# A change to a kernel

A Trainium2 kernel in raw Bass. Each change is traced through the code before it is run; then its result is given, and at the end why.

## The inputs

From the reference program:

~~~python
D_MODEL = 1024
BATCH = 1
SEQ = 256
DEPTH = 2
N_META = 16
BLOCK = 128
WINDOW = 128
RET_HEADS = 8
RET_QK_DIM = D_MODEL // 16
RET_V_DIM = D_MODEL // 8
ATT_Q_HEADS = 8
ATT_KV_HEADS = 2
ATT_GROUP = ATT_Q_HEADS // ATT_KV_HEADS
ATT_HEAD_DIM = D_MODEL // 16
ROPE_DIM = ATT_HEAD_DIM // 4
ROPE_THETA = 500000.0
XPOS_THETA = 10000.0
D_FF = 4 * D_MODEL
EPS = 1e-6
NEG_INF = -1e30
RET_QK = RET_HEADS * RET_QK_DIM
RET_V = RET_HEADS * RET_V_DIM
ATT_Q = ATT_Q_HEADS * ATT_HEAD_DIM
ATT_KV = ATT_KV_HEADS * ATT_HEAD_DIM
SPLITS = (RET_QK, RET_QK, RET_V, RET_V, ATT_Q, ATT_KV, ATT_KV, D_MODEL, D_MODEL)
D_IN = sum(SPLITS)
DEPTH_2 = 1
HEAD_DIM = 64
N_HEADS = D_MODEL // HEAD_DIM
N_HEADS_SB = N_HEADS // 2
N_HEADS_DIL = N_HEADS - N_HEADS_SB
D_SB = N_HEADS_SB * HEAD_DIM
D_DIL = N_HEADS_DIL * HEAD_DIM
DIL_PATTERNS = ((128, 1), (512, 4), (2048, 16))
N_BUCKETS = 32
MAX_DISTANCE = 2048
N_EXPERTS = 16
N_GROUPS = 4
EXPERTS_PER_GROUP = N_EXPERTS // N_GROUPS
def setup_inputs(seed=0):
    out = dict(first_inputs(seed))
    for name, value in second_inputs(seed + 1).items():
        if name != "x":
            out[name + "_2"] = value
    return out
def setup_inputs(seed=0):
    import zlib
    import numpy as np
    out = dict(_drawn_inputs(seed))
    spreads = {}
    factors = {'attn_sink': 8.0, 'g_sb_2': 4.657, 'g_dil_2': 4.711, 'ln2_b_2': 2.721, 'b_router_2': 6.099}
    for name, (base, spread) in spreads.items():
        noise = np.random.default_rng([zlib.crc32(name.encode()), seed]).standard_normal(out[name].shape)
        drawn = base * np.exp(spread * noise) if base else spread * noise
        out[name] = __import__('jax').numpy.asarray(drawn.astype(out[name].dtype))
    for name, factor in factors.items():
        out[name] = (out[name] * factor).astype(out[name].dtype)
    return out
~~~

## The kernel

This version passes the check below. Parts that the changes do not touch are left out, as marked.

~~~python
from contextlib import ExitStack
import concourse.bass as bass
from concourse import mybir
F32 = mybir.dt.float32
F32R = mybir.dt.float32r
ALU = mybir.AluOpType
ACT = mybir.ActivationFunctionType
AX = mybir.AxisListType
D = 1024
SEQ = 256
META = 16
TOK = SEQ + META
LAYERS = 2
KT = D // 128
PAIRS = 4
D_FF = 4 * D
FF_HALVES = 2
FF_BLOCKS = D_FF // 128 // FF_HALVES
EXPERTS = 16
TILES = [(0, 128), (128, 128), (256, TOK - 256)]
SPAN = 2 * TOK
ALPHA = 2.0 ** 0.25
RMS_EPS, HEAD_EPS, LN_EPS = 1e-6, 1e-6, 1e-5
NEG = -1e30
SLOTS = 4
G_GATE, G_SIG, G_RET, G_ATT = 0, 2, 6, 10
G_RETO, G_ATTO, G_MIX, G_FF = 12, 14, 15, 17
G_HALF = 8
G_LAYER = 33
G_QKV = LAYERS * G_LAYER
G_OUT = G_QKV + 6
G_EXP = G_OUT + 2
G_END = G_EXP + 6 * EXPERTS
GROUPS = G_END + 2
RAW = 6
A_GATE, A_SIG, A_RET, A_ATT, A_RETO, A_ATTO, A_MIX, A_FF = 0, 4, 12, 20, 23, 27, 31, 35
A_HALF = 12
A_LAYER = 59
A_QKV = LAYERS * A_LAYER
A_OUT = A_QKV + 12
A_EXP = A_OUT + 4
C_GAIN, C_DECAY, C_SINK, C_LAYER = 0, 32, 48, 56
C_LN, C_GHEAD, C_BROUTER, C_SECOND = 0, 32, 40, 56
LN_SETS = 6
def load_exp_ln(nc, act):
    act.add_instruction(mybir.InstLoadActFuncSet(
        name=nc.get_next_instruction_name(), engine=mybir.EngineType.Activation,
        act_func_set_id=LN_SETS, ins=[], outs=[]))
def build_program(nc, weights, h_in, layer_par, second_par, rope, toeplitz, att_mask, squares,
                  stick, bias_map, bias_add, rel_bias, w_router, tie_order, lanes, ln_rows, out):
    with ExitStack() as ctx:
        def sb(name, shape, dt=F32):
            return ctx.enter_context(nc.sbuf_tensor(name, shape, dt))
        def sem(name):
            return ctx.enter_context(nc.semaphore(name))
# ... lines 56 to 65 left out
        q_att = sb("q_att", [128, PAIRS, TOK])
        raw_qk = sb("raw_qk", [128, 2, TOK])
        raw_v = sb("raw_v", [128, 2, TOK])
        q_rot = sb("q_rot", [128, TOK])
        k_rot = sb("k_rot", [128, TOK])
# ... lines 71 to 74 left out
        decay = probs[:, 0:2 * SPAN].rearrange("p (j n) -> p j n", j=2)
# ... lines 76 to 93 left out
        def two_tiles(t):
            axes = "p a n -> p (a n)"
            return t[:, :, :].rearrange(axes)[:, 0:2 * 384].rearrange("p (j n) -> p j n", j=2)
# ... lines 97 to 114 left out
        bias_dram = nc.dram_tensor("bias_dram", (8, 512), F32).ap()
        PERM_R, PERM_A, CENTER, IDENT, ONES_D, ONES_HEAD, ONES_HALF, AFTER, ALL_ONES, FLIP = range(10)
        banks = ctx.enter_context(nc.psum_tensor("banks", [128, 8, 512], F32))
        lin = [banks[:, i, :] for i in range(2)]
        ps = [banks[:, 2 + i, :] for i in range(6)]
        def flat(t):
            return t[:, :, :].rearrange("p a n -> p (a n)")
        ROW = D
        tok_hi, tok_lo = flat(f_hi)[:, 0:2 * ROW], flat(f_lo)[:, 0:2 * ROW]
        out_hi, out_lo = flat(f_hi)[:, 2 * ROW:3 * ROW], flat(f_lo)[:, 2 * ROW:3 * ROW]
        PAIR = 2 * 128
# ... lines 126 to 147 left out
        acc_free = [sem("acc_free0"), sem("acc_free1")]
# ... lines 149 to 160 left out
        gates_ready = sem("gates_ready")
        ret_raw, perm_done, ret_rot = sem("ret_raw"), sem("perm_done"), sem("ret_rot")
        v_turned, v_ready = sem("v_turned"), sem("v_ready")
        decay_arg, decay_ready = sem("decay_arg"), sem("decay_ready")
        scores, decayed = sem("scores"), sem("decayed")
        head_out, squared, var_done, head_rs = sem("head_out"), sem("squared"), sem("var_done"), sem("head_rs")
        y_ready, y_hi, y_lo = sem("y_ready"), sem("y_hi"), sem("y_lo")
        a_raw, a_perm, a_rot, a_vt, a_v = sem("a_raw"), sem("a_perm"), sem("a_rot"), sem("a_vt"), sem("a_v")
        a_stage, a_qperm, a_qrot = sem("a_stage"), sem("a_qperm"), sem("a_qrot")
        a_scores, a_max, a_exp, a_prob, a_pt, a_ptc, a_o, a_hi, a_lo = [
            sem("a_" + n) for n in ("scores", "max", "exp", "prob", "pt", "ptc", "o", "hi", "lo")]
# ... lines 172 to 204 left out
        N_CONST = 12
        TURNS, TAKES = (17, 19, 21, 22), (19, 21, 22, 23)
        block = ctx.enter_context(nc.Block())
        def at(t, i, n=TOK, p=slice(0, 128), c0=0):
            if type(i) is int:
                return t[p, i, c0:c0 + n]
            return t[p, bass.ds(i, 1), c0:c0 + n].rearrange("p a n -> p (a n)")
        def col(t, i):
            return t[:, bass.ds(i, 1)] if type(i) is not int else t[:, i:i + 1]
        @block.sync
        def _(sp):
            sp.dma_start(h[:, :, :], h_in).then_inc(h_in_s, 16)
            for dst, src in ((par, layer_par), (par2, second_par), (rope_t, rope), (dist, toeplitz),
                             (mask, att_mask), (sq, squares), (tri, stick), (bmap, bias_map),
                             (badd, bias_add), (relb, rel_bias), (wr, w_router), (early, tie_order)):
                sp.dma_start(dst[tuple(slice(None) for _ in dst.shape)], src).then_inc(consts, 16)
            with sp.Fori(0, G_EXP) as g:
                for s in range(SLOTS):
# ... lines 223 to 235 left out
            def stream(p):
                with sp.Fori(0, (G_END - G_EXP) * SLOTS // RAW) as g:
                    for i in range(RAW):
                        sp.wait_ge(split_ready, g * RAW + (first + p * (G_END - G_EXP) * SLOTS + i + SLOTS + 1))
                        sp.dma_start(raw_x[i], weights[bass.ds(g * RAW + (first + RAW + i), 1)]
                                     .rearrange("a p m -> p (a m)")).then_inc(landed_x[i], 16)
# ... lines 242 to 265 left out
        def _(pe):
            def chunk_mm(g, s, bank, rhs, kts, n, first=True, last=True, lhs_k=0, done=True, split_k=None):
# ... lines 268 to 280 left out
                return mm
            def chunk(g, s, bank, a, rhs, kts, n, first=True, last=True, split_k=None):
                pe.wait_ge(split_ready, g * SLOTS + (s + 1 + SLOTS))
                if first:
                    pe.wait_ge(acc_free[bank], a + 1)
                chunk_mm(g, s, bank, rhs, kts, n, first, last, split_k=split_k)
            def group(g, a, rhs, n, split_k=None):
                for s in range(SLOTS):
                    chunk(g, s, s % 2, a + s // 2, rhs, range(KT), n, split_k=split_k if s == 0 else None)
            def pre_norm(l, which):
                for k in range(KT):
                    pe.wait_ge(norm_sq, (l * 2 + which) * KT + (k + 1))
                    mm = pe.matmul(ps[0][:, 0:TOK], sq[:, ONES_D, :], wide[:, k, :], start=k == 0, stop=k == KT - 1)
                mm.then_inc(norm_bc, 1)
            def post_norm(l, which):
                pe.wait_ge(norm_sum, l * 2 + (which + 1))
                pe.matmul(ps[0][:, 0:TOK], sq[:, ONES_D, :], row_sum[:, 0:TOK], start=True, stop=True)\
                    .then_inc(norm_bc, 1)
            X = (x_hi, x_lo)
            FF = (f_hi, f_lo)
# ... lines 301 to 303 left out
            with pe.Fori(0, LAYERS) as l:
                G = l * G_LAYER
                A = l * A_LAYER
                pre_norm(l, 0)
                with pe.Fori(0, 2) as i:
                    group(G + G_GATE + i, A + A_GATE + i * 2, X, TOK, (u_lo, l * 2 * KT))
                with pe.Fori(0, 4) as i:
                    group(G + G_SIG + i, A + A_SIG + i * 2, X, TOK)
                with pe.Fori(0, PAIRS) as i:
                    u = l * PAIRS + i
                    group(G + G_RET + i, A + A_RET + i * 2, X, TOK)
                    for j in range(2):
                        pe.wait_ge(ret_raw, u * 4 + j + 1)
                        pe.matmul(ps[j][:, 0:TOK], sq[:, PERM_R, :], raw_qk[:, j, :],
                                  start=True, stop=True).then_inc(perm_done, 1)
                    for j in range(2):
                        pe.wait_ge(ret_raw, u * 4 + j + 3)
                        for t, (t0, tn) in enumerate(TILES):
                            mm = pe.matmul(ps[2 + j][0:tn, t * 128:(t + 1) * 128], raw_v[:, j, t0:t0 + tn],
                                           sq[:, CENTER, :], start=True, stop=True)
                        mm.then_inc(v_turned, 1)
                    pe.wait_ge(ret_rot, u * 2 + 2)
                    bank = [[0, 1, 4], [5, 2, 3]]
                    for j in range(2):
                        p = slice(64 * j, 64 * j + 64)
# ... lines 329 to 331 left out
                            mm = pe.matmul(ps[bank[j][t]][0:tn, 0:TOK], k_rot[p, t0:t0 + tn], q_rot[p, :],
                                           start=True, stop=True)
                        mm.then_inc(scores, 1)
                    for j in range(2):
                        pe.wait_ge(decayed, u * 2 + j + 1)
                        for t, (t0, tn) in enumerate(TILES):
                            mm = pe.matmul(ps[bank[j][0]][:, 0:TOK], v_tok[0:tn, j, t, :], prob_t[0:tn, j, t, :],
                                           start=t == 0, stop=t == 2)
                        mm.then_inc(head_out, 1)
                    for j in range(2):
                        pe.wait_ge(squared, u * 2 + j + 1)
                        pe.matmul(ps[bank[j][1]][:, 0:TOK], sq[:, ONES_HEAD, :], head_sq[:, j, :],
                                  start=True, stop=True).then_inc(var_done, 1)
                for s in range(SLOTS):
                    chunk(G + G_ATT, s, s % 2, A + A_ATT + s // 2, X, range(KT), TOK)
                for s in range(2):
                    chunk(G + G_ATT + 1, s, s % 2, A + A_ATT + 2, X, range(KT), TOK)
                for s in range(2, SLOTS):
                    pe.drain()
                    pe.wait_ge(split_ready, (G + G_ATT + 1) * SLOTS + (s + 1 + SLOTS))
                    pe.sem_inc(chunk_done, 1)
                pe.wait_ge(a_raw, l * 2 + 1)
                pe.matmul(ps[0][:, 0:TOK], sq[:, PERM_A, :], raw_qk[:, 1, :], start=True, stop=True)\
                    .then_inc(a_perm, 1)
                pe.wait_ge(a_raw, l * 2 + 2)
                for t, (t0, tn) in enumerate(TILES):
                    mm = pe.matmul(ps[2][0:tn, t * 128:(t + 1) * 128], raw_v[:, 0, t0:t0 + tn],
                                   sq[:, IDENT, :], start=True, stop=True)
                mm.then_inc(a_vt, 1)
                def reto_chunk(i, s):
                    pe.wait_ge(y_lo, (l + 1) * 2 * PAIRS)
                    chunk(G + G_RETO + i, s, s % 2, A + A_RETO + i * 2 + s // 2, FF, range(KT), TOK)
                with pe.Fori(0, PAIRS // 2) as i:
                    for q in range(2):
                        u = l * PAIRS + i * 2 + q
                        pe.wait_ge(a_rot, l + 1)
                        pe.wait_ge(a_v, l + 1)
                        pe.wait_ge(a_stage, u + 1)
                        pe.matmul(ps[0][:, 0:TOK], sq[:, PERM_A, :], raw_qk[:, 0, :], start=True, stop=True)\
# ... lines 371 to 387 left out
                        for j in range(2):
# ... lines 389 to 393 left out
                            mm.then_inc(a_o, 1)
                pe.wait_ge(a_lo, (l + 1) * 2 * PAIRS)
                for s in range(SLOTS):
                    pe.wait_ge(split_ready, (G + G_ATTO) * SLOTS + (s + 1 + SLOTS))
                    for b in range(2):
                        pe.wait_ge(acc_free[b], A + A_ATTO + s + 1)
                        chunk_mm(0, s, b, FF, range(8, 12), TOK, lhs_k=4 * b, done=b == 1)
                with pe.Fori(0, 2) as i:
# ... lines 402 to 416 left out
            def stage_values(u, kind):
                pe.wait_ge(s_stage, u * 2 + (kind + 1))
                for t in range(2):
                    mm = pe.matmul(ps[2 + kind][:, t * 128:(t + 1) * 128],
                                   raw_v[:, kind, t * 128:(t + 1) * 128], sq[:, IDENT, :], start=True, stop=True)
                mm.then_inc(s_vt, 1)
            def head_output(u, kind, ready, weights_t):
                pe.wait_ge(s_v, u * 2 + (kind + 1))
                for j in range(2):
                    p = slice(64 * j, 64 * j + 64)
                    pe.wait_ge(ready, u * 2 + (j + 1))
                    pe.matmul(ps[4 - kind][p, 0:SEQ], v_tok[:, kind, 0, p], weights_t[:, j, 0:SEQ],
                              start=True, stop=False)
                    mm = pe.matmul(ps[4 - kind][p, 128:SEQ], v_tok[:, kind, 1, p], weights_t[:, j, SEQ:384],
                                   start=False, stop=True)
                mm.then_inc(s_o, 1)
            with pe.Fori(0, PAIRS) as u:
# ... lines 434 to 450 left out
                for j in range(2):
                    pe.wait_ge(s_L, u * 2 + j + 1)
                    L = log_rest[:, j, :]
# ... lines 454 to 457 left out
                for j in range(2):
                    pe.wait_ge(d_prob, u * 2 + j + 1)
                    P = dil_flat[:, j, :]
# ... lines 461 to 472 left out
            def layer_norm(k):
                pe.wait_ge(ln_s1, k + 1)
                pe.matmul(ps[0][:, 0:SEQ], sq[:, ONES_D, :], row_sum[:, 0:SEQ], start=True, stop=True)\
                    .then_inc(ln_mean, 1)
                pe.wait_ge(ln_s2, k + 1)
                pe.matmul(ps[1][:, 0:SEQ], sq[:, ONES_D, :], row_sum[:, 0:SEQ], start=True, stop=True)\
                    .then_inc(ln_var, 1)
# ... lines 480 to 515 left out
            def gather(j):
                src = (tok_hi, tok_lo)[j // 2]
                for i in range(KT // 2):
                    k = i + KT // 2 * (j % 2)
                    for t in range(2):
                        mm = pe.matmul(two_banks[0][:, i * PAIR:(i + 1) * PAIR],
                                       src[:, t * ROW + k * 128:t * ROW + (k + 1) * 128], sel[t],
                                       start=t == 0, stop=t == 1)
                mm.then_inc(gathered, 1)
            def scatter():
                for t in range(2):
                    for src in (out_lo, out_hi):
                        for b in range(2):
                            mm = pe.matmul(banks[:, 4 + 2 * t + b, :], sel_t[t],
                                           src[:, b * 512:(b + 1) * 512], start=False, stop=False,
                                           skip_group_check=True)
                mm.then_inc(scattered, 1)
            def experts(p):
# ... lines 534 to 539 left out
                with pe.Fori(0, EXPERTS // 2) as pair:
                    for q in range(2):
                        E = pair * 2 + (q + EXPERTS * p)
                        def rows(n, hi, lo, x0, dst):
                            s, k = n % SLOTS, n % KT
                            pe.wait_ge(split_ready,
                                       (pair * 12 + (base + 6 * q + n // SLOTS)) * SLOTS + (s + 1 + SLOTS))
                            wh, wl = [w[:, s, :, :].rearrange("p k m -> p (k m)") for w in (w_hi, w_lo)]
                            steps = [(lo, wh), (hi, wl), (hi, wh)]
                            for i, (x, w) in enumerate(steps):
                                for b in range(2):
                                    mm = pe.matmul(banks[:, 2 * dst + b, :], x[:, k, x0:x0 + 128],
                                                   w[:, b * 512:(b + 1) * 512],
                                                   start=k == 0 and i == 0, stop=k == KT - 1 and i == 2)
                            mm.then_inc(chunk_done, 1)
# ... lines 555 to 576 left out
                        for n in range(16, 24):
                            if n == 16 and q == 0:
                                pe.wait_ge(slot_gate_s, pair + (EXPERTS // 2 * p + 1))
                            if n in (16, 20):
                                pe.wait_ge(hid_lo, E * 2 + (1 if n == 16 else 2))
                            rows(n, slot_h_hi, slot_h_lo, 0, q)
                            if q == 1 and n in TURNS:
# ... lines 584 to 603 left out
        def _(act):
            A_ = nc.scalar.activation
            def split(g, s):
                act.wait_ge(landed[s], (g + 1) * 16)
                act.wait_ge(chunk_done, g * SLOTS + (s + 1))
                A_(w_hi[:, s, :, :], raw[:, s, :, :], ACT.Copy).then_inc(hi_ready, 1)
            def ahead(g, s):
                split(g + (s + 2) // SLOTS, (s + 2) % SLOTS)
            def product(g, s):
                act.wait_ge(chunk_done, g * SLOTS + (s + 1 + SLOTS))
            def power_half(dst, src, scale, bias):
                A_(dst, src, ACT.Ln, scale=scale, bias=bias)
                act.drain()
                return A_(dst, dst, ACT.Exp, scale=-0.5)
            def evac(g, s, dst, func=ACT.Copy, scale=1.0):
                product(g, s)
                return A_(dst, lin[s % 2][:, 0:TOK], func, scale=scale)
            def squares(w):
                for k in range(KT):
                    act.wait_ge(h_ready, w * KT + (k + 1))
                    A_(wide[:, k, :], h[:, k, :], ACT.Square).then_inc(norm_sq, 1)
# ... lines 625 to 627 left out
            with act.Fori(0, LAYERS) as l:
                G = l * G_LAYER
                load_exp_ln(nc, act)
                act.wait_ge(lay_ready, l + 1)
                A_(decay_rate[:, :], lay[:, C_DECAY:C_DECAY + 16], ACT.Exp).then_inc(rate_ready, 1)
                squares(l * 2)
                act.wait_ge(norm_bc, l * 4 + 1)
# ... lines 635 to 639 left out
                with act.Fori(0, 2) as i:
                    for s in range(SLOTS):
                        ahead(G + G_GATE + i, s)
                        evac(G + G_GATE + i, s, at(gates, i * 4 + s), ACT.Silu).then_inc(acc_free[s % 2], 1)
                with act.Fori(0, 4) as i:
                    for s in range(SLOTS):
                        ahead(G + G_SIG + i, s)
                        evac(G + G_SIG + i, s, at(gates, i * 4 + (s + KT)), ACT.Sigmoid).then_inc(acc_free[s % 2], 1)
                act.drain().then_inc(gates_ready, 1)
                load_exp_ln(nc, act)
                with act.Fori(0, PAIRS) as i:
                    u = l * PAIRS + i
                    g = G + G_RET + i
                    for j in range(2):
                        act.wait_ge(decay_arg, u * 2 + j + 1)
                        A_(decay[:, j, :], decay[:, j, :], ACT.Exp, scale=-1.0).then_inc(decay_ready, 1)
                    for s in range(SLOTS):
                        ahead(g, s)
                        product(g, s)
                        dst = raw_qk[:, s, :] if s < 2 else raw_v[:, s - 2, :]
                        A_(dst, lin[s % 2][:, 0:TOK], ACT.Copy).then_inc(ret_raw, 1)
                        act.drain().then_inc(acc_free[s % 2], 1)
                    for j in range(2):
                        act.wait_ge(v_turned, u * 2 + j + 1)
                        A_(v_tok[:, j, 0:2, :], ps[2 + j][:, 0:256].rearrange("p (t n) -> p t n", t=2), ACT.Copy)
                        A_(v_tok[0:16, j, 2, :], ps[2 + j][0:16, 256:384], ACT.Copy).then_inc(v_ready, 1)
                    for j in range(2):
                        act.wait_ge(head_out, u * 2 + j + 1)
                        A_(head_sq[:, j, :], ps[(0, 5)[j]][:, 0:TOK], ACT.Square).then_inc(squared, 1)
                    for j in range(2):
                        act.wait_ge(var_done, u * 2 + j + 1)
                        power_half(head_rstd[:, j, :], ps[(1, 2)[j]][:, 0:TOK], 1.0, eps[:, 0:1]).then_inc(head_rs, 1)
                    for j in range(2):
                        act.wait_ge(y_ready, u * 2 + j + 1)
                        A_(at(f_hi, i * 2 + j), head_y[:, j, :], ACT.Copy).then_inc(y_hi, 1)
                for s in range(SLOTS):
                    g = G + G_ATT
                    ahead(g, s)
                    product(g, s)
                    if s < 2:
                        dst = raw_qk[:, 1, :] if s == 0 else raw_v[:, 0, :]
                        A_(dst, lin[s % 2][:, 0:TOK], ACT.Copy).then_inc(a_raw, 1)
                        act.drain().then_inc(acc_free[s % 2], 1)
                    else:
                        A_(q_att[:, s - 2, :], lin[s % 2][:, 0:TOK], ACT.Copy).then_inc(acc_free[s % 2], 1)
                for s in range(SLOTS):
                    g = G + G_ATT + 1
                    ahead(g, s)
                    if s < 2:
                        product(g, s)
                        A_(q_att[:, s + 2, :], lin[s % 2][:, 0:TOK], ACT.Copy).then_inc(acc_free[s % 2], 1)
                act.wait_ge(a_vt, l + 1)
                A_(v_tok[:, 0, 0:2, :], ps[2][:, 0:256].rearrange("p (t n) -> p t n", t=2), ACT.Copy)
                A_(v_tok[0:16, 0, 2, :], ps[2][0:16, 256:384], ACT.Copy).then_inc(a_v, 1)
                act.drain()
                with act.Fori(0, PAIRS // 2) as i:
                    for q in range(2):
                        u = l * PAIRS + i * 2 + q
                        A_(raw_qk[:, 0, :], at(q_att, i * 2 + q), ACT.Copy).then_inc(a_stage, 1)
                        for j in range(2):
                            act.wait_ge(a_max, u * 2 + j + 1)
# ... lines 701 to 724 left out
                with act.Fori(0, 2) as i:
                    for s in range(SLOTS):
                        ahead(G + G_MIX + i, s)
                        if s == 0:
                            act.wait_ge(m_lo, (l + 1) * KT)
                        evac(G + G_MIX + i, s, at(wide, i * 4 + s)).then_inc(acc_free[s % 2], 1)
                        act.drain().then_inc(mix_ready, 1)
                act.wait_ge(norm_bc, l * 4 + 2)
# ... lines 733 to 753 left out
            with act.Fori(0, 6) as i:
                for s in range(SLOTS):
                    ahead(i + G_QKV, s)
                    product(i + G_QKV, s)
                    A_(at(gates, i * 4 + s, SEQ), lin[s % 2][:, 0:SEQ], ACT.Copy).then_inc(acc_free[s % 2], 1)
            act.drain()
            with act.Fori(0, PAIRS) as u:
# ... lines 761 to 779 left out
                for j in range(2):
                    act.wait_ge(d_max, u * 2 + j + 1)
                    P = dil_flat[:, j, :]
# ... lines 783 to 804 left out
            def layer_norm(k):
                act.wait_ge(ln_c, k + 1)
                A_(gates[:, 0:KT, 0:SEQ], wide[:, :, 0:SEQ], ACT.Square).then_inc(ln_sq, 1)
                act.wait_ge(ln_var, k + 1)
                power_half(rstd[:, 0:SEQ], ps[1][:, 0:SEQ], 1.0, eps[:, 1:2]).then_inc(ln_rs, 1)
# ... lines 810 to 820 left out
            def experts(p):
                base = G_EXP + p * (G_END - G_EXP)
                def take_x(j, P):
                    act.wait_ge(gathered, P * 4 + (j + 1))
                    dst = (slot_x_hi, slot_x_lo)[j // 2].rearrange("p k n -> p (k n)")
                    A_(dst[:, ROW * (j % 2):ROW * (j % 2) + ROW], two_banks[0], ACT.Copy).then_inc(x_got, 1)
                for j in range(4):
                    take_x(j, 9 * p)
                def ahead_x(pair, q, n):
                    m = 24 * q + n + 2
                    s = m % SLOTS
                    act.wait_ge(landed_x[m % RAW], (pair * 8 + (64 * p + m // RAW + 1)) * 16)
                    act.wait_ge(chunk_done, (pair * 12 + (base + m // SLOTS)) * SLOTS + (s + 1))
                    A_(w_hi[:, s, :, :].rearrange("p k m -> p (k m)"), raw_x[m % RAW], ACT.Copy).then_inc(hi_ready, 1)
                with act.Fori(0, EXPERTS // 2) as pair:
                    for q in range(2):
                        E = pair * 2 + (q + EXPERTS * p)
# ... lines 838 to 864 left out
        def _(dve):
            TT, TS, STT = nc.vector.tensor_tensor, nc.vector.tensor_scalar, nc.vector.scalar_tensor_tensor
            def split(g, s):
                dve.wait_ge(hi_ready, g * SLOTS + (s + 1))
                TT(w_lo[:, s, :, :], raw[:, s, :, :], w_hi[:, s, :, :], ALU.subtract).then_inc(split_ready, 1)
            def ahead(g, s):
                split(g + (s + 2) // SLOTS, (s + 2) % SLOTS)
            def product(g, s):
                dve.wait_ge(chunk_done, g * SLOTS + (s + 1 + SLOTS))
            def scaled_input(w, which, gain):
                dve.wait_ge(norm_rstd, w + 1)
                def lower(k):
                    dve.wait_ge(u_hi, which * KT + k + 1)
                    TT(x_lo[:, k, :], wide[:, k, :], x_hi[:, k, :], ALU.subtract).then_inc(u_lo, 1)
# ... lines 879 to 886 left out
            def add_square(v, b):
                TT(head_sq[:, b, :], v, v, ALU.mult)
                dve.drain()
                TT(row_sum[:, :], row_sum[:, :], head_sq[:, b, :], ALU.add)
            def add_normed(w, gain):
                dve.drain().then_inc(norm_sum, 1)
                dve.wait_ge(norm_rstd, w + 1)
                for k0 in (0, KT // 2):
                    ks = range(k0, k0 + KT // 2)
                    for k in ks:
                        STT(wide[:, k, :], wide[:, k, :], lay[:, gain + k:gain + k + 1], rstd[:, :],
                            ALU.mult, ALU.mult)
                    dve.drain()
                    for k in ks:
                        TT(h[:, k, :], h[:, k, :], wide[:, k, :], ALU.add).then_inc(h_ready, 1)
                dve.drain()
            def rope(dst, raw_in, turned, tab):
                TT(head_sq[:, 0, :], raw_in, rope_t[:, tab, :], ALU.mult)
                TT(head_sq[:, 1, :], turned, rope_t[:, tab + 1, :], ALU.mult)
                dve.drain()
                return TT(dst, head_sq[:, 0, :], head_sq[:, 1, :], ALU.add)
# ... lines 908 to 911 left out
            dve.sem_inc(split_ready, SLOTS)
            dve.sem_inc(acc_free[0], 1)
            dve.sem_inc(acc_free[1], 1)
            dve.wait_ge(h_in_s, 16)
            dve.wait_ge(consts, 16 * N_CONST)
            dve.sem_inc(h_ready, KT)
            dve.wait_ge(bmm_s, 1)
# ... lines 919 to 921 left out
            with dve.Fori(0, LAYERS) as l:
                G = l * G_LAYER
# ... lines 924 to 926 left out
                with dve.Fori(0, 6) as i:
                    for s in range(SLOTS):
                        ahead(G + G_GATE + i, s)
                with dve.Fori(0, PAIRS) as i:
                    dve.wait_ge(gates_ready, l + 1)
                    dve.wait_ge(rate_ready, l + 1)
                    u = l * PAIRS + i
                    g = G + G_RET + i
                    for j in range(2):
                        TS(decay[:, j, :], dist[:, 0, :], col(decay_rate, i * 2 + j), None, ALU.mult)
                    dve.drain()
                    for j in range(2):
                        STT(decay[:, j, :], dist[:, 1, :], col(decay_rate, i * 2 + (8 + j)), decay[:, j, :],
                            ALU.mult, ALU.add).then_inc(decay_arg, 1)
                    ahead(g, 0)
                    ahead(g, 1)
                    ahead(g, 2)
                    for j in range(2):
                        dve.wait_ge(perm_done, u * 2 + j + 1)
                        rope((q_rot, k_rot)[j][:, :], raw_qk[:, j, :], ps[j][:, 0:TOK], 2 * j).then_inc(ret_rot, 1)
                        dve.drain()
                        if j == 0:
                            ahead(g, 3)
                    for j in range(2):
                        dve.wait_ge(scores, u * 2 + j + 1)
                        dve.wait_ge(decay_ready, u * 2 + j + 1)
                        for t, (t0, tn) in enumerate(TILES):
                            TT(prob_t[0:tn, j, t, :], ps[((0, 1, 4), (5, 2, 3))[j][t]][0:tn, 0:TOK],
                               decay[0:tn, j, 256 - t0:256 - t0 + TOK], ALU.mult)
                        dve.drain().then_inc(decayed, 1)
                    for j in range(2):
                        dve.wait_ge(head_rs, u * 2 + j + 1)
                        TT(head_y[:, j, :], ps[(0, 5)[j]][:, 0:TOK], head_rstd[:, j, :], ALU.mult)
                    dve.drain()
                    for j in range(2):
                        TT(head_y[:, j, :], head_y[:, j, :], at(gates, i * 2 + j), ALU.mult)
                    dve.drain().then_inc(y_ready, 2)
                    for j in range(2):
                        dve.wait_ge(y_hi, u * 2 + j + 1)
                        TT(at(f_lo, i * 2 + j), head_y[:, j, :], at(f_hi, i * 2 + j), ALU.subtract)
                    dve.drain().then_inc(y_lo, 2)
                for s in range(SLOTS):
                    ahead(G + G_ATT, s)
                for s in range(SLOTS):
                    ahead(G + G_ATT + 1, s)
                dve.wait_ge(a_perm, l + 1)
                rope(k_rot[:, :], raw_qk[:, 1, :], ps[0][:, 0:TOK], 6).then_inc(a_rot, 1)
                dve.drain()
                def reto(i, s):
                    ahead(G + G_RETO + i, s)
                    product(G + G_RETO + i, s)
                    TT(at(wide, i * 4 + s), lin[s % 2][:, 0:TOK], at(gates, i * 4 + (s + KT)), ALU.mult)\
                        .then_inc(acc_free[s % 2], 1)
                with dve.Fori(0, PAIRS // 2) as i:
                    for q in range(2):
                        u = l * PAIRS + i * 2 + q
                        dve.wait_ge(a_qperm, u + 1)
                        rope(q_rot[:, :], raw_qk[:, 0, :], ps[0][:, 0:TOK], 4).then_inc(a_qrot, 1)
                        dve.drain()
                        for j in range(2):
# ... lines 987 to 1012 left out
                def mix_lower(ks):
                    for k in ks:
                        dve.wait_ge(m_hi, l * KT + k + 1)
                        TT(x_lo[:, k, :], wide[:, k, :], x_hi[:, k, :], ALU.subtract).then_inc(m_lo, 1)
                    dve.drain()
                for s in range(SLOTS):
                    ahead(G + G_ATTO, s)
                    product(G + G_ATTO, s)
                    for b in range(2):
                        TT(head_y[:, b, :], lin[b][:, 0:TOK], gates[:, 2 * KT + 2 * s + b, :], ALU.mult)\
                            .then_inc(acc_free[b], 1)
                    dve.drain()
                    for b in range(2):
# ... lines 1026 to 1040 left out
                with dve.Fori(0, FF_HALVES) as f:
                    with dve.Fori(0, 4) as i:
                        g = G + G_FF + f * G_HALF + i
                        n = (l * FF_HALVES + f) * FF_BLOCKS + i * 4
                        for s in range(SLOTS):
                            ahead(g, s)
                            product(g, s)
                            dst = head_y[:, s % 2, :]
                            TS(dst, lin[s % 2][:, 0:TOK], 0.0, None, ALU.max).then_inc(acc_free[s % 2], 1)
                            dve.drain()
                            TT(dst, dst, dst, ALU.mult).then_inc(f_act, 1)
# ... lines 1052 to 1075 left out
            with dve.Fori(0, PAIRS) as u:
# ... lines 1077 to 1082 left out
                for j in range(2):
                    dve.wait_ge(s_log, u * 2 + j + 1)
                    sp_ = prob_flat[:, j, :]
                    L = log_rest[:, j, :]
# ... lines 1087 to 1091 left out
                for j in range(2):
                    dve.wait_ge(d_exp, u * 2 + j + 1)
                    P = dil_flat[:, j, :]
# ... lines 1095 to 1175 left out
            for t in range(2):
                R = lambda i, n=16: rt[:, t, i, 0:n]
# ... lines 1178 to 1220 left out
            def experts(p):
                base = G_EXP + p * (G_END - G_EXP)
                def select(pair):
                    for i in range(2):
                        for t in range(2):
                            TS(sel[t][:, 128 * i:128 * i + 128], lane[:, 2 + 128 * p:130 + 128 * p],
                               col(slot_of[:, t, :], pair * 2 + i), None, ALU.is_equal)
                    dve.drain().then_inc(sel_ready, 1)
# ... lines 1229 to 1231 left out
                def ahead_x(pair, q, n):
                    m = 24 * q + n + 2
                    s = m % SLOTS
                    dve.wait_ge(hi_ready, (pair * 12 + (base + m // SLOTS)) * SLOTS + (s + 1))
                    TT(w_lo[:, s, :, :].rearrange("p k m -> p (k m)"), raw_x[m % RAW],
                       w_hi[:, s, :, :].rearrange("p k m -> p (k m)"), ALU.subtract).then_inc(split_ready, 1)
                with dve.Fori(0, EXPERTS // 2) as pair:
                    for q in range(2):
                        e = pair * 2 + q
                        E = pair * 2 + (q + EXPERTS * p)
# ... lines 1242 to 1298 left out
_INS = ["weights", "h_in", "layer_par", "second_par", "rope", "toeplitz", "att_mask", "squares", "stick",
        "bias_map", "bias_add", "rel_bias", "w_router", "tie_order", "lanes", "ln_rows"]
def feature_blocks(v):
    import numpy as np
    v = np.asarray(v)
    return np.moveaxis(v.reshape(*v.shape[:-1], -1, 128), -1, 0)
def lay_out_weights(x):
    import numpy as np
    weights = np.zeros((GROUPS * SLOTS, 128, KT * 128), np.float32)
    def tile_rows(w):
        return w.reshape(-1, 128, w.shape[-1]).transpose(1, 0, 2)
    def put(at, w, block, k0=0):
        weights[at] = w[:, k0:k0 + KT, block * 128:(block + 1) * 128].reshape(128, -1)
    for l in range(LAYERS):
# ... lines 1313 to 1315 left out
        q_r, k_r, v_r, g_r, q_a, k_a, v_a, gate_r, gate_a = [
            tile_rows(w_in[:, a:b]) for a, b in zip(cuts[:-1], cuts[1:])]
        q_a = q_a.reshape(128, KT, 2, PAIRS, 64).transpose(0, 1, 3, 2, 4).reshape(128, KT, 512)
        order = [(g_r, b) for b in range(KT)] + [(gate_r, b) for b in range(KT)] + [(gate_a, b) for b in range(KT)]
        for i in range(PAIRS):
            order += [(q_r, i), (k_r, i), (v_r, 2 * i), (v_r, 2 * i + 1)]
        order += [(k_a, 0), (v_a, 0)] + [(q_a, i) for i in range(PAIRS)]
        for n, (w, b) in enumerate(order):
            put(at + n, w, b)
        ret_o, mix_o = tile_rows(x["w_ret_o"][l]), tile_rows(x["w_mix_o"][l])
# ... lines 1326 to 1357 left out
def bucket(dist):
    import math
    import numpy as np
    d = np.maximum(dist, 0)
    ratio = np.log(np.maximum(d, 1).astype(np.float32) / np.float32(16)) / np.float32(math.log(2048 / 16))
    large = np.minimum(16 + (ratio * np.float32(16)).astype(np.int32), 31)
    return np.where(d < 16, d, large)
def tables():
# ... lines 1366 to 1368 left out
    rope = np.zeros((128, 8, TOK), f)
    turn = {}
    for at, (theta, dim) in ((0, (10000.0, 64)), (4, (500000.0, 16))):
# ... lines 1372 to 1377 left out
        for n, t in enumerate((cos / 8, sin / 8, cos, sin)):
            rope[:, at + n] = np.tile(t, (2, 1))
# ... lines 1380 to 1401 left out
    bias_add = np.tile(add, (8, 1))
    own, other = np.arange(4)[:, None], np.arange(4)[None, :]
    tie_order = np.tile((other < own).astype(f).ravel(), (128, 4))
    lanes = np.concatenate([np.arange(128)[:, None] + [[0, 128]], np.tile(np.arange(SEQ), (128, 1))], 1).astype(f)
    return dict(rope=rope, toeplitz=toeplitz, att_mask=att_mask, squares=np.ascontiguousarray(squares),
                stick=stick, bias_map=bias_map, bias_add=bias_add, tie_order=tie_order, lanes=lanes)
def kernel(**inputs):
# ... lines 1409 to 1430 left out
    args = [nc.dram_tensor(n, a.shape, mybir.dt.from_np(a.dtype), kind="ExternalInput").ap()
            for n, a in arrays.items()]
    args.append(nc.dram_tensor("y_out", (2, 128, D), F32, kind="ExternalOutput").ap())
# ... lines 1434 to 1437 left out
~~~

## The check

Each version is built for the chip and then run in the instruction-level simulator with its race detector on. The run must end, and the outputs must be finite and agree with the reference within bounds. A version can fail by a data race, a semaphore race, a deadlock, NaN or inf, wrong values, a read of memory that it has not written, or a refusal by the build. The simulator fills memory that was never written with NaN and refuses most reads of bytes that still belong to an earlier tile.

## Change 1, to the kernel above

~~~diff
--- before.py
+++ after.py
@@ -165,7 +165,7 @@
         scores, decayed = sem("scores"), sem("decayed")
         head_out, squared, var_done, head_rs = sem("head_out"), sem("squared"), sem("var_done"), sem("head_rs")
         y_ready, y_hi, y_lo = sem("y_ready"), sem("y_hi"), sem("y_lo")
-        a_raw, a_perm, a_rot, a_vt, a_v = sem("a_raw"), sem("a_perm"), sem("a_rot"), sem("a_vt"), sem("a_v")
+        a_perm, a_rot, a_vt, a_v = sem("a_perm"), sem("a_rot"), sem("a_vt"), sem("a_v")
         a_stage, a_qperm, a_qrot = sem("a_stage"), sem("a_qperm"), sem("a_qrot")
         a_scores, a_max, a_exp, a_prob, a_pt, a_ptc, a_o, a_hi, a_lo = [
             sem("a_" + n) for n in ("scores", "max", "exp", "prob", "pt", "ptc", "o", "hi", "lo")]
@@ -309,19 +309,23 @@
                     group(G + G_GATE + i, A + A_GATE + i * 2, X, TOK, (u_lo, l * 2 * KT))
                 with pe.Fori(0, 4) as i:
                     group(G + G_SIG + i, A + A_SIG + i * 2, X, TOK)
+                group(G + G_RET, A + A_RET, X, TOK)
                 with pe.Fori(0, PAIRS) as i:
                     u = l * PAIRS + i
-                    group(G + G_RET + i, A + A_RET + i * 2, X, TOK)
-                    for j in range(2):
-                        pe.wait_ge(ret_raw, u * 4 + j + 1)
+                    raw_at = (l * (PAIRS + 1) + i) * SLOTS
+                    def next_chunk(s):
+                        chunk(G + (G_RET + 1) + i, s, s % 2, A + A_RET + i * 2 + (2 + s // 2), X, range(KT), TOK)
+                    for j in range(2):
+                        pe.wait_ge(ret_raw, raw_at + (j + 1))
                         pe.matmul(ps[j][:, 0:TOK], sq[:, PERM_R, :], raw_qk[:, j, :],
                                   start=True, stop=True).then_inc(perm_done, 1)
                     for j in range(2):
-                        pe.wait_ge(ret_raw, u * 4 + j + 3)
+                        pe.wait_ge(ret_raw, raw_at + (j + 3))
                         for t, (t0, tn) in enumerate(TILES):
                             mm = pe.matmul(ps[2 + j][0:tn, t * 128:(t + 1) * 128], raw_v[:, j, t0:t0 + tn],
                                            sq[:, CENTER, :], start=True, stop=True)
                         mm.then_inc(v_turned, 1)
+                    next_chunk(0)
                     pe.wait_ge(ret_rot, u * 2 + 2)
                     bank = [[0, 1, 4], [5, 2, 3]]
                     for j in range(2):
@@ -332,28 +336,29 @@
                             mm = pe.matmul(ps[bank[j][t]][0:tn, 0:TOK], k_rot[p, t0:t0 + tn], q_rot[p, :],
                                            start=True, stop=True)
                         mm.then_inc(scores, 1)
+                    next_chunk(1)
                     for j in range(2):
                         pe.wait_ge(decayed, u * 2 + j + 1)
                         for t, (t0, tn) in enumerate(TILES):
                             mm = pe.matmul(ps[bank[j][0]][:, 0:TOK], v_tok[0:tn, j, t, :], prob_t[0:tn, j, t, :],
                                            start=t == 0, stop=t == 2)
                         mm.then_inc(head_out, 1)
+                    next_chunk(2)
                     for j in range(2):
                         pe.wait_ge(squared, u * 2 + j + 1)
                         pe.matmul(ps[bank[j][1]][:, 0:TOK], sq[:, ONES_HEAD, :], head_sq[:, j, :],
                                   start=True, stop=True).then_inc(var_done, 1)
-                for s in range(SLOTS):
-                    chunk(G + G_ATT, s, s % 2, A + A_ATT + s // 2, X, range(KT), TOK)
+                    next_chunk(3)
                 for s in range(2):
                     chunk(G + G_ATT + 1, s, s % 2, A + A_ATT + 2, X, range(KT), TOK)
                 for s in range(2, SLOTS):
                     pe.drain()
                     pe.wait_ge(split_ready, (G + G_ATT + 1) * SLOTS + (s + 1 + SLOTS))
                     pe.sem_inc(chunk_done, 1)
-                pe.wait_ge(a_raw, l * 2 + 1)
+                pe.wait_ge(ret_raw, (l + 1) * (PAIRS + 1) * SLOTS - 2)
                 pe.matmul(ps[0][:, 0:TOK], sq[:, PERM_A, :], raw_qk[:, 1, :], start=True, stop=True)\
                     .then_inc(a_perm, 1)
-                pe.wait_ge(a_raw, l * 2 + 2)
+                pe.wait_ge(ret_raw, (l + 1) * (PAIRS + 1) * SLOTS - 1)
                 for t, (t0, tn) in enumerate(TILES):
                     mm = pe.matmul(ps[2][0:tn, t * 128:(t + 1) * 128], raw_v[:, 0, t0:t0 + tn],
                                    sq[:, IDENT, :], start=True, stop=True)
@@ -647,41 +652,46 @@
                         evac(G + G_SIG + i, s, at(gates, i * 4 + (s + KT)), ACT.Sigmoid).then_inc(acc_free[s % 2], 1)
                 act.drain().then_inc(gates_ready, 1)
                 load_exp_ln(nc, act)
+                def take(g, s):
+                    product(g, s)
+                    dst = raw_qk[:, s, :] if s < 2 else raw_v[:, s - 2, :]
+                    A_(dst, lin[s % 2][:, 0:TOK], ACT.Copy).then_inc(ret_raw, 1)
+                    act.drain().then_inc(acc_free[s % 2], 1)
+                for s in range(SLOTS):
+                    ahead(G + G_RET, s)
+                    take(G + G_RET, s)
                 with act.Fori(0, PAIRS) as i:
                     u = l * PAIRS + i
-                    g = G + G_RET + i
-                    for j in range(2):
-                        act.wait_ge(decay_arg, u * 2 + j + 1)
-                        A_(decay[:, j, :], decay[:, j, :], ACT.Exp, scale=-1.0).then_inc(decay_ready, 1)
-                    for s in range(SLOTS):
-                        ahead(g, s)
-                        product(g, s)
-                        dst = raw_qk[:, s, :] if s < 2 else raw_v[:, s - 2, :]
-                        A_(dst, lin[s % 2][:, 0:TOK], ACT.Copy).then_inc(ret_raw, 1)
-                        act.drain().then_inc(acc_free[s % 2], 1)
+                    g = G + (G_RET + 1) + i
                     for j in range(2):
                         act.wait_ge(v_turned, u * 2 + j + 1)
                         A_(v_tok[:, j, 0:2, :], ps[2 + j][:, 0:256].rearrange("p (t n) -> p t n", t=2), ACT.Copy)
                         A_(v_tok[0:16, j, 2, :], ps[2 + j][0:16, 256:384], ACT.Copy).then_inc(v_ready, 1)
+                    ahead(g, 0)
+                    for j in range(2):
+                        act.wait_ge(decay_arg, u * 2 + j + 1)
+                        A_(decay[:, j, :], decay[:, j, :], ACT.Exp, scale=-1.0).then_inc(decay_ready, 1)
+                    for s in range(2):
+                        if s > 0:
+                            ahead(g, s)
+                        act.wait_ge(ret_rot, u * 2 + (s + 1))
+                        take(g, s)
                     for j in range(2):
                         act.wait_ge(head_out, u * 2 + j + 1)
                         A_(head_sq[:, j, :], ps[(0, 5)[j]][:, 0:TOK], ACT.Square).then_inc(squared, 1)
+                    ahead(g, 2)
+                    take(g, 2)
                     for j in range(2):
                         act.wait_ge(var_done, u * 2 + j + 1)
                         power_half(head_rstd[:, j, :], ps[(1, 2)[j]][:, 0:TOK], 1.0, eps[:, 0:1]).then_inc(head_rs, 1)
+                    ahead(g, 3)
                     for j in range(2):
                         act.wait_ge(y_ready, u * 2 + j + 1)
                         A_(at(f_hi, i * 2 + j), head_y[:, j, :], ACT.Copy).then_inc(y_hi, 1)
-                for s in range(SLOTS):
-                    g = G + G_ATT
-                    ahead(g, s)
-                    product(g, s)
-                    if s < 2:
-                        dst = raw_qk[:, 1, :] if s == 0 else raw_v[:, 0, :]
-                        A_(dst, lin[s % 2][:, 0:TOK], ACT.Copy).then_inc(a_raw, 1)
-                        act.drain().then_inc(acc_free[s % 2], 1)
-                    else:
-                        A_(q_att[:, s - 2, :], lin[s % 2][:, 0:TOK], ACT.Copy).then_inc(acc_free[s % 2], 1)
+                    take(g, 3)
+                act.drain()
+                A_(q_att[:, 0, :], raw_qk[:, 0, :], ACT.Copy)
+                A_(q_att[:, 1, :], raw_v[:, 1, :], ACT.Copy)
                 for s in range(SLOTS):
                     g = G + G_ATT + 1
                     ahead(g, s)
@@ -927,11 +937,16 @@
                 with dve.Fori(0, 6) as i:
                     for s in range(SLOTS):
                         ahead(G + G_GATE + i, s)
+                for s in range(SLOTS):
+                    ahead(G + G_RET, s)
                 with dve.Fori(0, PAIRS) as i:
-                    dve.wait_ge(gates_ready, l + 1)
+                    u = l * PAIRS + i
+                    g = G + (G_RET + 1) + i
+                    for j in range(2):
+                        dve.wait_ge(perm_done, u * 2 + j + 1)
+                        rope((q_rot, k_rot)[j][:, :], raw_qk[:, j, :], ps[j][:, 0:TOK], 2 * j).then_inc(ret_rot, 1)
+                        dve.drain()
                     dve.wait_ge(rate_ready, l + 1)
-                    u = l * PAIRS + i
-                    g = G + G_RET + i
                     for j in range(2):
                         TS(decay[:, j, :], dist[:, 0, :], col(decay_rate, i * 2 + j), None, ALU.mult)
                     dve.drain()
@@ -939,14 +954,6 @@
                         STT(decay[:, j, :], dist[:, 1, :], col(decay_rate, i * 2 + (8 + j)), decay[:, j, :],
                             ALU.mult, ALU.add).then_inc(decay_arg, 1)
                     ahead(g, 0)
-                    ahead(g, 1)
-                    ahead(g, 2)
-                    for j in range(2):
-                        dve.wait_ge(perm_done, u * 2 + j + 1)
-                        rope((q_rot, k_rot)[j][:, :], raw_qk[:, j, :], ps[j][:, 0:TOK], 2 * j).then_inc(ret_rot, 1)
-                        dve.drain()
-                        if j == 0:
-                            ahead(g, 3)
                     for j in range(2):
                         dve.wait_ge(scores, u * 2 + j + 1)
                         dve.wait_ge(decay_ready, u * 2 + j + 1)
@@ -954,6 +961,9 @@
                             TT(prob_t[0:tn, j, t, :], ps[((0, 1, 4), (5, 2, 3))[j][t]][0:tn, 0:TOK],
                                decay[0:tn, j, 256 - t0:256 - t0 + TOK], ALU.mult)
                         dve.drain().then_inc(decayed, 1)
+                    ahead(g, 1)
+                    ahead(g, 2)
+                    dve.wait_ge(gates_ready, l + 1)
                     for j in range(2):
                         dve.wait_ge(head_rs, u * 2 + j + 1)
                         TT(head_y[:, j, :], ps[(0, 5)[j]][:, 0:TOK], head_rstd[:, j, :], ALU.mult)
@@ -961,12 +971,11 @@
                     for j in range(2):
                         TT(head_y[:, j, :], head_y[:, j, :], at(gates, i * 2 + j), ALU.mult)
                     dve.drain().then_inc(y_ready, 2)
+                    ahead(g, 3)
                     for j in range(2):
                         dve.wait_ge(y_hi, u * 2 + j + 1)
                         TT(at(f_lo, i * 2 + j), head_y[:, j, :], at(f_hi, i * 2 + j), ALU.subtract)
                     dve.drain().then_inc(y_lo, 2)
-                for s in range(SLOTS):
-                    ahead(G + G_ATT, s)
                 for s in range(SLOTS):
                     ahead(G + G_ATT + 1, s)
                 dve.wait_ge(a_perm, l + 1)
@@ -1319,7 +1328,7 @@
         order = [(g_r, b) for b in range(KT)] + [(gate_r, b) for b in range(KT)] + [(gate_a, b) for b in range(KT)]
         for i in range(PAIRS):
             order += [(q_r, i), (k_r, i), (v_r, 2 * i), (v_r, 2 * i + 1)]
-        order += [(k_a, 0), (v_a, 0)] + [(q_a, i) for i in range(PAIRS)]
+        order += [(q_a, 0), (k_a, 0), (v_a, 0)] + [(q_a, i) for i in range(1, PAIRS)]
         for n, (w, b) in enumerate(order):
             put(at + n, w, b)
         ret_o, mix_o = tile_rows(x["w_ret_o"][l]), tile_rows(x["w_mix_o"][l])
~~~

### Trace

1. Hunks in order.
- Semaphores: `a_raw` goes away.
- PE: `group(G + G_RET, ...)` is hoisted before the pair loop. `next_chunk(s)` issues group `G_RET + 1 + i` in four pieces. `ret_raw` waits use `raw_at = (l * 5 + i) * 4`. The separate `G_ATT` loop goes, and the PERM_A and v turn waits move to `ret_raw`.
- ACT: `take` copies lin banks into `raw_qk`/`raw_v`. The takes spread over the pair loop, and `q_att[:, 0:2]` is filled by copies afterwards.
- DVE: `G_RET` aheads are hoisted, rope moves before decay, `gates_ready` moves later, and the aheads spread.
- Host: `order` becomes q_a0, k_a, v_a, q_a1, q_a2, q_a3.

2. Indices. In trip i=0 the chunk group is G+7, with `a` = A+14, 14, 15, 15 for s=0..3. The hoisted group used A+12 and A+13. In trip i=3 the group is G+10 = `G_ATT`, with `a` = A+20, 20, 21, 21, and `G_ATT + 1` then uses A+22. These are the old accumulator counts, without a gap.

3. `ret_raw` totals. Each layer makes 4 + 4·4 = 20 increments. The 18th comes from take(G_ATT, 1), which holds k_a under the new order and writes `raw_qk[:, 1]`. The 19th is v_a into `raw_v[:, 0]`. The waits `(l + 1) * 20 - 2` and `- 1` match those. q_a0 lands in `raw_qk[:, 0]` and q_a1 in `raw_v[:, 1]`, and the two added copies read exactly these after `act.drain()`. Heads and weights agree.

4. Can the split pipeline lock? `ahead(g, s)` splits chunk n+2 and needs chunk n-2 done. ACT order in a trip: v copies, ahead 0, decay Exp, take 0, ahead 1, take 1, Square, ahead 2, take 2, rstd, ahead 3, f_hi, take 3. DVE order: rope, decay, ahead 0, prob, ahead 1, ahead 2, head_y, ahead 3, f_lo.
PE chunk 0 and 1 weights come from ahead(previous, 2) and (previous, 3), and chunk 2 from ahead 0. Chunk 3 comes from ahead 1, after `decayed`, which needs only `scores` and `decay_ready`. `head_out` needs `decayed`, already signalled before DVE waits for ahead 2. No cycle appears in the printed waits.

5. SBUF reuse. Does take(g, 0) overwrite `raw_qk[:, 0]` under rope or PERM_R? `act.wait_ge(ret_rot, u * 2 + (s + 1))` follows the rope's drain and its `perm_done` wait, so both readers are finished. `raw_v` is overwritten by takes 2 and 3, and ACT has already met `v_turned` for both j. `v_tok` is rewritten next trip, after ACT has passed `head_out`. `head_sq` as rope scratch is rewritten after DVE has passed `head_rs`, hence after `var_done`.

6. The moved `gates_ready` wait. `decay` was formerly written after it. Now DVE waits on `perm_done`, which follows `ret_raw`, which ACT signals after `act.drain().then_inc(gates_ready, 1)`. `rate_ready` still precedes the TS, and `gates_ready` precedes the gates read. That move is covered.

7. PSUM reuse across trips. Within trip i, `bank = [[0, 1, 4], [5, 2, 3]]` puts head outputs in `ps[0]` and `ps[5]`, and variances in `ps[1]` and `ps[2]`. The last readers are:
- DVE `TT(head_y[:, j, :], ps[(0, 5)[j]]...)` after `head_rs`;
- ACT `power_half(..., ps[(1, 2)[j]]...)` after `var_done`.
Trip i+1 on PE begins `pe.matmul(ps[j][:, 0:TOK], sq[:, PERM_R, :], ...)`, rewriting `ps[0]` and `ps[1]`. Which wait holds it behind those readers?

8. Before the change it was `ret_raw`. ACT copied pair i+1 only after it had met `y_ready` of pair i, which DVE signals after its drain, and after `power_half`. So the wait also protected the banks.

9. After the change, take l=0, i=0 to i=1. `raw_at` is 4, so the first perm waits for `ret_raw >= 5` and the second for 6. The 5th increment is take(G_RET+1, 0) and the 6th is take(G_RET+1, 1). Both run in ACT's trip 0 before its `head_out` wait, so neither says anything about `head_rs` or the head_y read.

10. Could PE be held by something in between? After the `var_done` matmuls it runs `next_chunk(3)`. Its `split_ready` count is reached by DVE's `ahead(g, 1)`, which precedes `dve.wait_ge(head_rs, ...)`. Its `acc_free[1]` needs the bank 1 frees through take(g, 1), before `head_out` on ACT. Part of `chunk_mm` is left out, but the printed waits for this chunk are those two, and the call passes `split_k=None`. The loop's next line is the perm wait. So nothing printed orders PE's write of `ps[0]` after DVE's read of it.

11. The gap in full. DVE's read of `ps[0]` waits on ACT's Ln, drain and Exp, while PE runs chunk 3 and then the perm. The same hole covers `ps[1]`: perm j=1 waits for 6, while ACT's Ln reads `ps[1]` after take(g, 2). For `ps[2]`, the v turn waits for `ret_raw >= 7`, which is take(g, 2), issued before `power_half` reads `ps[2]`. `ps[3]`, behind the 8th increment, follows `y_ready`. Chunk 3 being long delays PE but is no semaphore. The Trainium skill's PSUM page says that TensorE writing a bank and quadrant while VectorE or ScalarE accesses it is a collision that the hardware does not arbitrate.

12. The exit of the loop. PERM_A rewrites `ps[0]` after chunk (G_ATT+1, 1), whose split is DVE's `ahead(G_ATT, 3)`, issued after the drained head_y. That spot is ordered, so the trouble lies between trips of the pair loop.

13. Weighing. Index, weight order, SBUF and progress checks close. The unordered accesses to `ps[0]`, `ps[1]` and `ps[2]` between trips 0 and 1 of layer 0 come first. If timing let the write land early, wrong normalisation would follow, but the race detector should meet the missing order first. The forecast is a data race in PSUM.

Verdict before the run: it fails with a data race (chance of passing: 5 in 100).

### Result

The version failed with a data race.

~~~text
PsumBankConflict: PSUM bank conflict (core 0): PE WRITE(banks) and the earlier DVE READ(banks) both use PSUM bank 2, partitions 0-31, and nothing orders them: the earlier instruction is DVE instruction #71 and engine PE is only synchronized with DVE instructions through #69.
Prior Instruction I-6111 : DVE TensorTensor wait:S[head_rs]>=R[DVE_tmp_6029] out=[dt.float32@head_y_set:[[544, 128], [1, 272]]] in=[dt.float32@banks_set+1024:[[4096, 128], [1, 272]], dt.float32@head_rstd_set:[[544, 128], [1, 272]]] op=AluOpType.mult 
Current Instruction I-745 :  PE Matmult wait:S[ret_raw]>=R[PE_tmp_742] out=[dt.float32@banks_set+1024:[[4096, 128], [1, 272]]] in=[dt.float32@raw_qk_set:[[544, 128], [1, 272]], dt.float32@sq_set:[[1280, 128], [1, 128]]] start_tensor_calc=True stop_tensor_calc=True tile_size=(128, 128) tile_position=(0, 0)  update:S[perm_done]++1
~~~

## Trying a fix

Steps 7 to 11 found this. Bank 2 is `ps[0]`: I-745 is the PERM_R matmul waiting on `ret_raw`, I-6111 the head_y TT waiting on `head_rs`. DVE's read is #71, but PE is synchronized only through #69. A wait for the previous pair's `y_ready` covers `ps[1]` and `ps[2]` too.

~~~diff
--- before.py
+++ after.py
@@ -314,4 +314,5 @@
                     u = l * PAIRS + i
                     raw_at = (l * (PAIRS + 1) + i) * SLOTS
+                    pe.wait_ge(y_ready, u * 2)
                     def next_chunk(s):
                         chunk(G + (G_RET + 1) + i, s, s % 2, A + A_RET + i * 2 + (2 + s // 2), X, range(KT), TOK)
~~~

Two `y_ready` increments per pair make `u * 2` name exactly the previous pair. DVE's drain follows both head_y reads, and both `head_rs` waits cover ACT's Ln reads. Before that signal DVE and ACT need PE only through chunk 2 and `var_done`, all issued before the new wait, so no cycle appears. The first trip of each layer is already satisfied. The remaining risk is a second ordering fault in left-out lines or in the moved SBUF work. Chance of passing: 88 in 100.

The patched version passed the check.

The pass confirms that the wait at `u * 2` orders the reported pair without a deadlock or a second fault; the patched version was not run on a chip. It cures the fault and keeps the chunk spreading. PE gives up the overlap of the next pair's PERM_R matmuls with this pair's normalisation. `y_ready` also follows the gate multiply, which comes after the last PSUM read.

## Why change 1 failed

The deciding rule is on the Trainium skill's PSUM page: the hardware does not arbitrate a TensorE write against a VectorE read of one bank and quadrant. Before the change, ACT's `y_ready` wait stood ahead of its copies of the next pair, so `ret_raw` protected the banks as well. A chip can raise `PSUM_COLLISION` and give the reader wrong data if the accesses meet; that timing was not run.

The trace in hindsight. The forecast was right. Steps 8 to 10 decided it: the first names the protection that was lost, the second shows that the count asked for is met too early, and the third closes the detour through `next_chunk(3)`. Recounting gives the same values: 20 `ret_raw` increments a layer, waits of 18 and 19 for l=0, and `acc_free[1] >= 16` met by `take(g, 1)`.

The message settles the `ps[0]` pair. The `ps[1]` and `ps[2]` pairs of step 11 were not reported; the patched version orders them too, through `head_rs` and then `y_ready`. Step 10 left the body of `chunk_mm` unseen, and the message confirms that it supplied no missing order.

To carry over. When a software pipeline moves a producer's signal earlier, list every buffer, PSUM banks included, that the consumer overwrites after that wait, and check that the signal or another wait still orders the overwrite after each buffer's last reader of the previous trip.
